# A change to a kernel

A Trainium2 kernel in Tile. Each change is traced through the code before it is run; then its result is given, and at the end why.

## The inputs

From the reference program:

~~~python
D_MODEL = 1024
BATCH = 1
SEQ = 256
DEPTH = 2
GRID_W = 64
CTX_LEN = 256
N_EVEN = (DEPTH + 1) // 2
N_ODD = DEPTH // 2
EPS = 1e-6
ADA_CHUNKS = 6
H_A = 8
Q_LORA = 256
KV_LORA = 128
NOPE_DIM = 64
ROPE_DIM = 32
QK_DIM = NOPE_DIM + ROPE_DIM
V_DIM = 64
ROPE_BASE = 10000.0
Q_BLOCK = 128
H_R = 8
DK_R = 64
DV_R = 64
RET_CHUNK = 128
RET_W = H_R * DK_R
MLA_IN = Q_LORA + KV_LORA + ROPE_DIM
IN_WIDTH = MLA_IN + 4 * RET_W
MIX_W = H_A * V_DIM + H_R * DV_R
S5_GROUP = 16
S5_GROUPS = D_MODEL // S5_GROUP
S5_STATE = 64
S5_CHUNK = 128
DT_MIN = 1e-3
DT_MAX = 1e-1
D_FF = 4 * D_MODEL
D_MIX = D_MODEL
POOL_WIDTH = D_MIX // 4
POOL_WINDOWS = (2, 4, 8, 16)
POOL_GROUP_DIM = POOL_WIDTH // len(POOL_WINDOWS)
NSA_WIDTH = D_MIX - POOL_WIDTH
N_Q_HEADS = 8
HEAD_DIM = NSA_WIDTH // N_Q_HEADS
N_KV_GROUPS = 2
HEADS_PER_GROUP = N_Q_HEADS // N_KV_GROUPS
KV_WIDTH = N_KV_GROUPS * HEAD_DIM
N_BRANCHES = 3
CMP_STRIDE = 16
CMP_BLOCK = 2 * CMP_STRIDE
SLC_BLOCK = 64
N_SELECT = 16
def setup_inputs(seed=0):
    out = dict(first_inputs(seed))
    for name, value in second_inputs(seed + 1).items():
        if name != "x":
            out[name + "_2"] = value
    return out
def setup_inputs(seed=0):
    import zlib
    import numpy as np
    out = dict(_drawn_inputs(seed))
    spreads = {}
    factors = {'norm1_g': 8.0,
     'norm2_g': 4.368,
     'mla_q_norm_g': 8.0,
     'mla_kv_norm_g': 8.0,
     'mla_qn_g': 8.0,
     'mla_kn_g': 8.0,
     's5_a_re_f': 64.0,
     's5_a_im_f': 40.112,
     's5_b_re_f': 53.896,
     's5_b_im_f': 58.088,
     's5_c_re_f': 54.288,
     's5_c_im_f': 56.384,
     's5_log_dt_f': 48.032,
     's5_a_re_b': 64.0,
     's5_a_im_b': 41.16,
     's5_b_re_b': 56.808,
     's5_b_im_b': 58.104,
     's5_c_re_b': 57.0,
     's5_c_im_b': 57.68,
     's5_log_dt_b': 48.416,
     'pool_scale_2': 22.99,
     'cmp_pos_k_2': 64.0,
     'cmp_pos_v_2': 41.588,
     'ln1_b_2': 3.453,
     'b_gate_2': 2.973,
     'cmp_k_w1_2': 3.662,
     'cmp_k_w2_2': 3.771}
    for name, (base, spread) in spreads.items():
        noise = np.random.default_rng([zlib.crc32(name.encode()), seed]).standard_normal(out[name].shape)
        drawn = base * np.exp(spread * noise) if base else spread * noise
        out[name] = jnp.asarray(drawn.astype(out[name].dtype))
    for name, factor in factors.items():
        out[name] = (out[name] * factor).astype(out[name].dtype)
    return out
~~~

## The kernel

This version passes the check below. Parts that the changes do not touch are left out, as marked.

~~~python
import math
from contextlib import ExitStack
import numpy as np
import concourse.bass as bass
import concourse.tile as tile
from concourse import mybir
F32 = mybir.dt.float32
F32R = mybir.dt.float32r
BF16 = mybir.dt.bfloat16
I32 = mybir.dt.int32
AF = mybir.ActivationFunctionType
OP = mybir.AluOpType
# ... lines 13 to 16 left out
S = 256
# ... lines 18 to 62 left out
class Vec:
    def __init__(self):
        self.cols, self.off, self.n = [], {}, 0
    def add(self, name, a):
# ... lines 67 to 72 left out
        self.cols.append(a)
# ... lines 74 to 76 left out
def _consts():
# ... lines 78 to 97 left out
    c.add("dd", d)
# ... lines 99 to 218 left out
    def add(n, a, b=None):
# ... lines 220 to 252 left out
class K:
    def __init__(s, tc, A, out, voff, coff, ctx, dbg=None):
        s.tc, s.nc, s.A, s.out, s.dbg = tc, tc.nc, A, out, dbg or {}
        s.voff, s.coff = voff, coff
        e = ctx.enter_context
        s.ctx = ctx
        s.const = e(tc.tile_pool(name="const", bufs=1))
        s.wraw = e(tc.tile_pool(name="wraw", bufs=4))
        s.whi = e(tc.tile_pool(name="whi", bufs=4))
        s.wlo = e(tc.tile_pool(name="wlo", bufs=4))
        s.sm = e(tc.tile_pool(name="sm", bufs=2))
        s.pp = e(tc.tile_pool(name="pp", bufs=8, space=PSUM))
        s.res = e(tc.tile_pool(name="res", bufs=1, side="right"))
# ... lines 266 to 271 left out
    def ps(s, shape=(128, 512)):
        return s.pp.tile(list(shape), F32, name="ps", tag="ps")
# ... lines 274 to 276 left out
    def mm(s, out, lhsT, rhs, start=True, stop=True):
        s.last = s.nc.tensor.matmul(out, lhsT, rhs, start=start, stop=stop)
        if s.hold:
            s.after(s.hold, s.last)
            s.hold = None
# ... lines 282 to 288 left out
    def v(s, name):
        o, n = s.voff[name]
        return s.vec[:, o:o + n]
# ... lines 292 to 296 left out
        raw = s.wraw.tile([128, UC], F32, name="raw", tag="raw")
# ... lines 298 to 300 left out
        for _ in range(n):
# ... lines 302 to 305 left out
        raw, w = s.raws.pop(i)
# ... lines 307 to 331 left out
    def fmul(s, ps, name, u, x, nk=KT, m=128):
        hi, lo = s.unit(name, u)
        for k in range(nk):
            o = slice(k * m, (k + 1) * m)
            s.mm3(ps, (hi[:, o], lo[:, o]), x[k], k == 0, k == nk - 1)
    def fmulg(s, outs, x, nk=KT, m=128, early=0):
# ... lines 338 to 340 left out
        for k in range(early):
            o = slice(k * m, (k + 1) * m)
            for (ps, _, _), (hi, lo) in zip(outs, w):
                s.mm3(ps, (hi[:, o], lo[:, o]), x[k], k == 0, k == nk - 1)
        for k in range(early, nk):
            o = slice(k * m, (k + 1) * m)
# ... lines 347 to 349 left out
        for (ps, _, _), (hi, _) in zip(outs, w):
            for k in range(early, nk):
                s.mm(ps, hi[:, k * m:(k + 1) * m], x[k][1], False, k == nk - 1)
    def raw_begin(s, units, g, cols, es=None):
        nc = s.nc
        s.exr = ExitStack()
        if es:
            s.exr.callback(es.close)
        xrp = s.exr.enter_context(s.tc.tile_pool(name="xr", bufs=1, side="right"))
        hi, lo = (xrp.tile([128, KT, S + 2], F32R, name="xr" + n) for n in "hl")
        for j, (c, f) in enumerate(cols):
            nc.scalar.activation(hi[:, :, S + j], c, AF.Copy, scale=f)
# ... lines 362 to 364 left out
        s.raw = []
        s.rawg = s.raw_mul(units)
    def raw_add(s, k, v):
        hi, lo, g = s.xr
        s.nc.scalar.activation(hi[:, k, 0:S], v, AF.Copy, scale=g[:, k:k + 1])
        s.nc.vector.scalar_tensor_tensor(lo[:, k, 0:S], in0=v, scalar=g[:, k:k + 1], in1=hi[:, k, 0:S],
                                         op0=OP.mult, op1=OP.subtract)
    def raw_mul(s, units):
        hi, lo, _ = s.xr
        for i in range(0, len(units), 2):
            w = [s.unit(*u) for u in units[i:i + 2]]
            ps = [s.ps([128, S + 2]) for _ in w]
            for k in range(KT):
                if i == 0 and k == KT - 1:
                    s.n_pool = POOL_UNITS
                for z, (a, b) in zip(ps, w):
                    o = slice(k * 128, (k + 1) * 128)
# ... lines 382 to 385 left out
        for _ in range(n if s.xr else 0):
# ... lines 387 to 395 left out
        V = nc.vector
# ... lines 397 to 403 left out
        V.scalar_tensor_tensor(qd(t), in0=n[0], scalar=c[:, 0:1], in1=qd(ps[:, 0:S]), op0=OP.mult, op1=OP.add)
        V.tensor_tensor(qd(t), qd(t), n[1], op=OP.mult)
# ... lines 406 to 417 left out
    def setup(s):
        nc = s.nc
        s.vec = s.const.tile(list(s.A["vec"].shape), F32, name="vec")
        o, _ = s.voff["lg"]
# ... lines 422 to 430 left out
        V = nc.vector
# ... lines 432 to 442 left out
        for hp in range(4):
            for a in range(2):
                nc.gpsimd.memset(s.selh[64 * a:64 * a + 64, hp, 2 * hp + a:24:8], 1.0)
# ... lines 446 to 454 left out
        for i in range(6):
            g, j = divmod(i, 3)
# ... lines 457 to 460 left out
    def ada_begin(s):
# ... lines 462 to 466 left out
        nc.scalar.activation(th, cT, AF.Tanh, scale=0.5)
# ... lines 468 to 476 left out
        ps = s.ps()
# ... lines 478 to 497 left out
    def ada_load(s, q):
        w = [s.r2(F32) for _ in range(KT)]
# ... lines 500 to 503 left out
        ps = s.ps([128, 128])
# ... lines 505 to 509 left out
    def ada_quarter(s, q, ps):
# ... lines 511 to 516 left out
        d = slice(2 * q, 2 * q + 2)
# ... lines 518 to 526 left out
    def colsum(s, out, sq, q, start, stop, rows=128, w=None):
# ... lines 528 to 537 left out
        ps = s.ps() if out is None else out
# ... lines 539 to 552 left out
        ps = s.ps()
# ... lines 554 to 562 left out
                sq = s.sq.tile([128, T2], F32, name="sq", tag="sq")
# ... lines 564 to 571 left out
    def modnorm_steps(s, mk, x, bc, halves, gs, sh, mt=None):
        nc = s.nc
        for k in range(KT):
            h, lw = mk(), mk()
            t = (mt or mk)(F32)
            for c0, c1, m in halves:
                nc.vector.scalar_tensor_tensor(t[:, c0:c1], in0=x[:, k, c0:c1], scalar=gs[:, k, m:m + 1],
                                               in1=bc[:, c0:c1], op0=OP.mult, op1=OP.mult)
                nc.scalar.activation(h[:, c0:c1], t[:, c0:c1], AF.Identity, bias=sh[:, k, m:m + 1])
            def low(k=k, h=h, lw=lw, t=t):
                for c0, c1, m in halves:
                    s.low = nc.vector.scalar_tensor_tensor(lw[:, c0:c1], in0=t[:, c0:c1], scalar=sh[:, k, m:m + 1],
                                                           in1=h[:, c0:c1], op0=OP.add, op1=OP.subtract)
# ... lines 585 to 587 left out
        for _, low in out:
            low()
        return [o for o, _ in out]
    def modnorm_raw(s, mk, x, st):
        nc = s.nc
        _, _, g = s.xr
# ... lines 594 to 598 left out
        out = [(mk(), mk()) for _ in range(KT)]
        def apply():
            for k, (h, w) in enumerate(out):
                t = s.sq.tile([128, S], F32, name="lt", tag="lt", bufs=4)
                nc.vector.scalar_tensor_tensor(t, in0=x[:, k, 0:S], scalar=g[:, k:k + 1], in1=bc[:, 0:S],
                                               op0=OP.mult, op1=OP.mult)
                nc.scalar.activation(h, t, AF.Identity, bias=sh[:, k:k + 1])
                nc.vector.scalar_tensor_tensor(w, in0=t, scalar=sh[:, k:k + 1], in1=h, op0=OP.add, op1=OP.subtract)
                yield
        s.lng = apply()
        return out
    def split(s, src, h, lw):
        s.nc.scalar.copy(h, src)
        s.nc.vector.tensor_tensor(lw, src, h, op=OP.subtract)
        return h, lw
    def layer0(s):
        nc, tc = s.nc, s.tc
        x = s.x0 = s.res.tile([128, KT, T2], F32, name="x0")
        for k in range(0, KT, 2):
            nc.sync.dma_start(x[:, k:k + 2], s.A["xT"][:, k:k + 2])
# ... lines 619 to 625 stand in the diff
            s.cst = {}
            s.l0_proj(es, mx, x, H2)
            ohl = s.l0_attn(mx)
            m = s.mod[0]
            st = s.ps([128, 128])
            s.wout0(ohl, range(4, KT))
            sa = s.r2(F32)
            for d in range(KT):
                if d < WO0:
                    ps = s.wo[d][1]
                else:
                    ps = s.ps()
                    s.fmul(ps, "wout", d, ohl)
                for c0, c1, mm_ in H2:
                    nc.vector.scalar_tensor_tensor(x[:, d, c0:c1], in0=ps[:, c0:c1],
                                                   scalar=m[:, 2, d, mm_:mm_ + 1], in1=x[:, d, c0:c1],
                                                   op0=OP.mult, op1=OP.add)
                sq = s.sq.tile([128, T2], F32, name="sq", tag="sq") if d else sa
                nc.scalar.activation(sq, x[:, d], AF.Square)
                s.colacc(st, sq, 128, d, (sa, sa))
            s.dump("xm0", x)
        with ExitStack() as es:
            s.mlp(0, x, T2, H2, s.fill0(es), st)
        s.dump("x0", x)
    def ret_decay(s, mx):
        nc = s.nc
        V = nc.vector
        lg, y, w, z = (s.sm.tile([128, 16], F32, name="lg" + n) for n in "abcd")
        nc.scalar.activation(y, s.v("lg"), AF.Exp, scale=math.log(2.0))
        s.after(s.q0, V.tensor_scalar(w, y, -1.0, 1.0, op0=OP.mult, op1=OP.add))
        V.tensor_scalar(lg, w, -1.0, 1.0, op0=OP.mult, op1=OP.add)
        V.tensor_scalar(z, lg, 0.0, None, op0=OP.is_equal)
        V.tensor_tensor(lg, lg, z, op=OP.add)
        V.reciprocal(lg, lg)
        nc.scalar.activation(w, w, AF.Ln)
        V.tensor_tensor(w, w, z, op=OP.subtract)
        V.tensor_tensor(lg, lg, w, op=OP.mult)
        s.lg = mx.tile([128, 3, 16], F32, name="lgv")
# ... lines 664 to 666 left out
    def l0_proj(s, es, mx, x, halves):
        nc, tc = s.nc, s.tc
        V = nc.vector
# ... lines 670 to 673 left out
        wq.append(s.ada_load(1))
# ... lines 675 to 678 left out
        bc = s.rms_bcast(x, T2, pre=lambda: qs.append(s.ada_product(wq[0])))
        bs = s.r2(F32)
# ... lines 681 to 683 left out
        norm = s.modnorm_steps(s.r2, x, bs, halves, gs, s.mod[0][:, 0])
# ... lines 685 to 687 left out
        def quarter(q):
            s.ada_quarter(q, qs.pop() if q == 0 else s.ada_product(wq[q]))
            d = slice(2 * q, 2 * q + 2)
            V.scalar_tensor_tensor(gs[:, d], in0=s.mod[0][:, 1, d], scalar=1.0,
                                   in1=gv[:, d].unsqueeze(2).to_broadcast([128, 2, 2]), op0=OP.add, op1=OP.mult)
            for _ in range(2):
                hl, low = next(norm)
                low()
                h.append(hl)
        quarter(0)
        s.q0 = s.low
        for q in range(4):
# ... lines 700 to 702 left out
            for k in range(2):
# ... lines 704 to 706 left out
                o = slice(k * 512, (k + 1) * 512)
# ... lines 708 to 712 left out
                o = slice(kk * 128, (kk + 1) * 128)
                for z, (a, b) in zip(pz, wz):
                    s.mm3(z, (a[:, o], b[:, o]), h[kk], kk == 0, kk == 7)
        for n in ("mc", "ms", "rc", "rs", "dd"):
            o, w = s.coff[n]
            s.cst[n] = mx.tile([128, w], F32, name="c_" + n)
            nc.sync.dma_start(s.cst[n], s.A["cst"][:, o:o + w])
        rc, rs = s.c("rc"), s.c("rs")
        zc = [s.r2(F32) for _ in range(3)]
        s.kr = s.r2(F32)
        R = slice(64, 96)
# ... lines 724 to 738 left out
            sq = s.sq.tile([128, T2], F32, name="sq", tag="sq")
            nc.scalar.activation(sq, zc[i], AF.Square)
            s.colsum(st[i // 2], sq, 128, i != 1, i >= 1)
        sq = s.sq.tile([128, T2], F32, name="sq", tag="sq")
        nc.scalar.activation(sq[R], s.kr[R], AF.Square)
        s.colsum(kst, sq[R], 128, True, False, w=s.sel8[R])
        vv = mx.tile([128, 2, 128], F32, name="cv", tag="cv", bufs=1)
        V.tensor_scalar(vv[:, 0], st[0], 1.0 / 256, EPS, op0=OP.mult, op1=OP.add)
        V.tensor_scalar(vv[:, 1], st[1], 1.0 / 128, EPS, op0=OP.mult, op1=OP.add)
        rr = s.rsqrt(vv, [128, 2, 128], "c", pool=mx)
        r3 = s.parts(mx, rr, [128, 2, 128])
        V.tensor_scalar(s.kr[R], s.kr[R], kg[R, 0:1], None, op0=OP.mult)
        t = s.sq.tile([128, S], F32, name="shf", tag="shf")
        V.stream_shuffle(t[R], s.kr[R, 0:S], SWAP)
        V.tensor_tensor(t[R], t[R], ms[R], op=OP.mult)
        V.tensor_tensor(s.kr[R, 0:S], s.kr[R, 0:S], mc[R], op=OP.mult)
        V.tensor_tensor(s.kr[R, 0:S], s.kr[R, 0:S], t[R], op=OP.add)
        s.rv = []
        for t in range(4):
            mu = s.sm.tile([128, 8], F32, name="rvm", tag="rvm")
            p3 = pv[t].rearrange("p (h e) -> p h e", h=8)
            V.tensor_reduce(mu, p3, axis=AX.X, op=OP.add)
            V.tensor_scalar(mu, mu, 1.0 / 64, None, op0=OP.mult)
            rv = s.r2(F32)
            V.tensor_tensor(rv.rearrange("p (h e) -> p h e", h=8), p3,
                            mu.unsqueeze(2).to_broadcast([128, 8, 64]), op=OP.subtract)
            s.rv.append(rv)
        s.ret_decay(mx)
        s.s5_prologue()
        slab = es.enter_context(tc.tile_pool(name="slabq", bufs=9))
        s.rq, s.rk, s.sg = [], [], []
        for i in range(4, 12):
            ps = s.ps()
            s.fmul(ps, "win", i, h)
            f = 1.0 if i % 2 == 0 else 0.125
            dst = s.r2(F32)
            (s.rq if i % 2 == 0 else s.rk).append(dst)
            nc.scalar.activation(dst, ps, AF.Copy, scale=f)
            sh = s.sq.tile([128, S], F32, name="shf", tag="shf")
            V.stream_shuffle(sh, dst[:, 0:S], SWAP)
            nc.gpsimd.tensor_tensor(sh, sh, rs, op=OP.mult)
            V.tensor_tensor(dst[:, 0:S], dst[:, 0:S], rc, op=OP.mult)
            V.tensor_tensor(dst[:, 0:S], dst[:, 0:S], sh, op=OP.add)
            if i == 5:
                bq = s.colbcast3(r3[:, 0])
                bk = s.colbcast3(r3[:, 1])
                zs = []
                for n in range(3):
                    g = s.v("qng")[:, n:n + 1] if n < 2 else s.v("kvng")
                    V.scalar_tensor_tensor(zc[n], in0=zc[n], scalar=g, in1=(bk if n == 2 else bq),
                                           op0=OP.mult, op1=OP.mult)
                    zs.append(s.split(zc[n], s.r2(), s.r2()))
        uq = [s.unit("wuq", k) for k in range(2)]
        s.ka = []
        qst = s.ps([128, 128])
        s.qa = [slab.tile([128, T2], F32, name="slabq", tag="slabq") for _ in range(8)]
        def turn(q):
            t = s.sq.tile([128, S], F32, name="shf", tag="shf")
# ... lines 797 to 800 left out
        for i in range(6):
            g, j = divmod(i, 3)
            ps = s.ps()
            o = slice(i * 128, (i + 1) * 128)
# ... lines 805 to 807 left out
            sq = s.sq.tile([128, T2], F32, name="sq", tag="sq")
            nc.scalar.activation(sq, ps, AF.Square)
            V.tensor_scalar(q[:96], ps[:96], qg[:96, 0:1], None, op0=OP.mult)
            nc.scalar.activation(q4[32 * j:32 * j + 32], ps[96:128], AF.Copy, scale=qg[96:128, 1 + j:2 + j])
# ... lines 812 to 816 left out
        for hp in range(4):
            ps = s.ps()
            o = slice(hp * 128, (hp + 1) * 128)
            s.mm3(ps, (kh[:, o], kl[:, o]), zs[2], True, True)
            sq = s.sq.tile([128, T2], F32, name="sq", tag="sq")
            nc.scalar.activation(sq, ps, AF.Square)
            for a in range(2):
                k_ = s.r2(F32)
                s.ka.append(k_)
                r = slice(64 * a, 64 * a + 64)
                V.tensor_scalar(k_[:64], ps[r], kg[r, a:a + 1], None, op0=OP.mult)
                nc.gpsimd.tensor_copy(k_[R], s.kr[R])
            s.colsum(kst, sq, 128, False, hp == 3, w=s.selh[:, hp])
        s.va = []
        for t in range(4):
# ... lines 832 to 836 left out
            va = s.r2(F32)
            nc.scalar.copy(va, ps)
            s.va.append(va)
        vv = mx.tile([128, 2, 128], F32, name="cv", tag="cv", bufs=1)
        V.tensor_scalar(vv[:, 0], kst, 1.0 / 96, EPS, op0=OP.mult, op1=OP.add)
        V.tensor_scalar(vv[:, 1], qst, 1.0 / 96, EPS, op0=OP.mult, op1=OP.add)
        rr = s.rsqrt(vv, [128, 2, 128], "c", pool=mx)
        def gates(ts):
            for t in ts:
# ... lines 846 to 848 left out
                nc.scalar.activation(th, ps, AF.Tanh, scale=0.5)
                sg = s.r2(F32) if t < 3 else slab.tile([128, T2], F32, name="slabq", tag="slabq")
                V.scalar_tensor_tensor(sg, in0=th, scalar=1.0, in1=ps, op0=OP.add, op1=OP.mult)
                s.sg.append(sg)
        gates(range(2))
        pt = s.ps([128, 4, 32])
        nc.tensor.transpose(pt.rearrange("p j h -> p (j h)"), rr[:, 1], s.ident)
        s.rqs = mx.tile([128, 4, 8], F32, name="rqs")
        V.tensor_scalar(s.rqs, pt[:, :, 0:8], 96.0 ** -0.5, None, op0=OP.mult)
        r3 = s.parts(mx, rr[:, 0], [128, 128])
        for t in (2, 3):
            for hd in range(4 * t - 8, 4 * t - 4):
                bc = s.colbcast3(r3, hd, 96)
                V.tensor_tensor(s.ka[hd][:96], s.ka[hd][:96], bc[:96], op=OP.mult)
            gates((t,))
    def wout0(s, ohl, ks):
        for k in ks:
            o = slice(k * 128, k * 128 + 128)
            for (hi, lo), ps in s.wo:
                s.mm3(ps, (hi[:, o], lo[:, o]), ohl[k], k == 0, k == KT - 1)
    def l0_attn(s, mx):
        nc, tc = s.nc, s.tc
# ... lines 871 to 905 stand in the diff
                for a in range(2):
                    h = 2 * hp + a
                    sw, n = sws.pop((h, jt))
                    s.mm(po[64 * a:64 * a + 64, :n], s.rv[jt][:, h * 64:(h + 1) * 64], sw[:, :n], q == 0, q == 3)
            sq = s.sq.tile([128, T2], F32, name="sq", tag="sq")
            nc.scalar.activation(sq, po, AF.Square)
            V.tensor_tensor(s.sg[hp], po, s.sg[hp], op=OP.mult)
            s.colsum(st, sq, 128, hp == 0, hp == 3, w=s.selh[:, hp])
        def mla_score(h, t):
            n, k0 = (T2, 0) if t < 2 else (S, S)
            ps = s.ps()
            s.mm(ps[:, :n], s.qa[h][:96, t * 128:(t + 1) * 128], s.ka[h][:96, k0:k0 + n])
            m = s.sm.tile([128, 4], F32, name="mxv", bufs=6)
            V.tensor_reduce(m[:, 0:1], ps[:, :n], axis=AX.X, op=OP.max)
            rc_ = s.rqs[:, t, h:h + 1]
            V.tensor_scalar(m[:, 1:2], m[:, 0:1], rc_, -1.0, op0=OP.mult, op1=OP.mult)
            pe = s.r2(F32)
            nc.scalar.activation(pe[:, :n], ps[:, :n], AF.Exp, bias=m[:, 1:2], scale=rc_, accum_out=m[:, 2:3])
            V.reciprocal(m[:, 3:4], m[:, 2:3])
            V.tensor_scalar(pe[:, :n], pe[:, :n], m[:, 3:4], None, op0=OP.mult)
            sc[h, t] = pe, n
        def mla_tr(h, t):
            pe, n = sc.pop((h, t))
            nj = n // 128
            if t in (0, 2):
                pts[h, t // 2] = [s.r2(F32) for _ in range(nj // 2)]
            ptp = s.ps([128, 4, 128])
            for j in range(nj):
                nc.tensor.transpose(ptp[:, j], pe[:, j * 128:(j + 1) * 128], s.ident)
            i0 = (t % 2) * 128
            for i, p in enumerate(pts[h, t // 2]):
                cp = V.tensor_copy if i else nc.scalar.copy
                cp(p.rearrange("p (j i) -> p j i", j=2)[:, :, i0:i0 + 128], ptp[:, 2 * i:2 * i + 2])
        def mla_pv(hp):
            po = s.ps()
            for g, js in ((0, range(4)), (1, (2, 3))):
                for q, j in enumerate(js):
                    for a in range(2):
                        h = 2 * hp + a
                        p = pts[h, g][q // 2][:, (q % 2) * S:(q % 2) * S + S]
                        s.mm(po[64 * a:64 * a + 64, g * S:(g + 1) * S], s.va[j][:, h * 64:(h + 1) * 64], p,
                             q == 0, q == len(js) - 1)
            ohl[hp] = s.split(po, s.r2(), s.r2())
        items = [(h, t) for h in range(8) for t in range(4)]
# ... lines 950 to 963 stand in the diff
            j = i - LAG - 2
            if 0 <= j < len(items) and j % 8 == 7:
                ret_pv(j // 8)
                mla_pv(j // 8)
            if i % 2:
                next(ada, None)
        for _ in ada:
            pass
        vv = s.sm.tile([128, 128], F32, name="nv", tag="nv", bufs=1)
        V.tensor_scalar(vv, st, 1.0 / 64, EPS, op0=OP.mult, op1=OP.add)
        rr = s.parts(mx, s.rsqrt(vv, [128, 128], "n128"), [128, 128])
        s.wo = [(s.unit("wout", d), s.ps()) for d in range(WO0)]
        s.wout0(ohl, range(4))
        for hp in range(4):
            bc = s.ps()
            for j in range(4):
                for a in range(2):
                    h = 2 * hp + a
                    s.mm(bc[64 * a:64 * a + 64, j * 128:(j + 1) * 128],
                         s.oh3[:, j, h:h + 1].to_broadcast([128, 64]), rr)
            V.scalar_tensor_tensor(s.sg[hp], in0=s.sg[hp], scalar=0.5, in1=bc, op0=OP.mult, op1=OP.mult)
            ohl[4 + hp] = s.split(s.sg[hp], s.r2(), s.r2())
        return ohl
    def mlp(s, l, x, T, halves, fill=iter(()), st=None):
        nc, tc = s.nc, s.tc
        m = s.mod[l]
        with ExitStack() as es:
            s.sq = es.enter_context(tc.tile_pool(name="sqm", bufs=2))
            s.xrp = es.enter_context(tc.tile_pool(name="xrm", bufs=1)) if l else None
            hb = es.enter_context(tc.tile_pool(name="hid", bufs=5 if l == 0 else 32))
            eh = ExitStack()
            hp = eh.enter_context(tc.tile_pool(name="hm", bufs=16))
            mk = lambda: hp.tile([128, T], F32R, name="hm", tag="hm")
# ... lines 997 to 1004 left out
            for c in range(32 // nf):
                hid = []
                for f in range(nf):
# ... lines 1008 to 1016 left out
                    elif l == 0 and c == 0 and f < 2:
                        if f == 0:
                            first = [s.ps() for _ in range(2)]
                            s.fmulg([(z[:, :T], f"m1_{l}", i) for i, z in enumerate(first)], h)
# ... lines 1021 to 1024 left out
                    r = s.sq.tile([128, T], F32, name="sq", tag="sq")
                    nc.scalar.activation(r[:, :T], ps[:, :T], AF.Relu, bias=cb)
# ... lines 1027 to 1030 left out
                    hid.append(s.split(q[:, :T], a, b))
                if c == 32 // nf - 1:
# ... lines 1033 to 1035 left out
                    if l:
                        s.xp = s.ctx.enter_context(tc.tile_pool(name="xp", bufs=1, side="right"))
                        s.xs = []
                    else:
# ... lines 1040 to 1042 left out
                        s.s5cp = s.s5g.enter_context(tc.tile_pool(name="s5cp", bufs=8, side="right"))
                        s.s5cs = {}
                if l == 0:
                    if c == 7:
                        s.oq = es.enter_context(tc.tile_pool(name="oq", bufs=1))
                    prep = s.s5_prep(x, c == 7)
                    for d in range(0, KT, 2):
# ... lines 1050 to 1060 left out
                        for i, f in at:
                            o = (i * 4 + f) * 128
                            s.mm3(ps[i][:, :T], (hi[:, o:o + 128], lo[:, o:o + 128]), hid[f], f == 0, f == nf - 1)
                            if f == nf - 1:
                                for c0, c1, mi in halves:
                                    nc.vector.scalar_tensor_tensor(x[:, d + i, c0:c1], in0=ps[i][:, c0:c1],
                                                                   scalar=m[:, 5, d + i, mi:mi + 1],
                                                                   in1=x[:, d + i, c0:c1], op0=OP.mult, op1=OP.add)
# ... lines 1069 to 1071 left out
                for d in range(KT if l else 0):
# ... lines 1073 to 1078 left out
                    for c0, c1, mi in halves:
                        nc.vector.scalar_tensor_tensor(x[:, d, c0:c1], in0=ps[:, c0:c1], scalar=m[:, 5, d, mi:mi + 1],
                                                       in1=x[:, d, c0:c1], op0=OP.mult, op1=OP.add)
                    nc.gpsimd.tensor_scalar(x[:, d, S:T2], x[:, d, 0:S], ALPHA, None, op0=OP.mult)
                    s.xs.append(s.split(x[:, d, 0:S], *(s.xp.tile([128, S], F32R, name=f"x{n}{d}", tag=f"x{n}{d}")
# ... lines 1084 to 1087 left out
    def fill0(s, es):
        yield from s.s5_tables(es)
    def s5_prologue(s):
        nc, tc = s.nc, s.tc
        V = nc.vector
# ... lines 1093 to 1098 left out
        with tc.tile_pool(name="s5p", bufs=1) as tp:
# ... lines 1100 to 1111 left out
            nc.scalar.activation(dt, s.v("sdt"), AF.Exp)
            s.after(s.q0, V.tensor_tensor(zr, dt, are, op=OP.mult))
            tt(zi, dt, aim, OP.mult)
            nc.scalar.activation(th, zr, AF.Tanh, scale=0.5)
            nc.scalar.activation(b, zr, AF.Exp)
# ... lines 1117 to 1126 left out
            nc.scalar.activation(hs, zi, AF.Sin, scale=0.5)
# ... lines 1128 to 1194 left out
            f, w = slice(0, 64), slice(64, 128)
# ... lines 1196 to 1203 left out
    def s5_tables(s, es):
# ... lines 1205 to 1210 left out
        tp = e2.enter_context(tc.tile_pool(name="s5t", bufs=1, side="right"))
        tp2 = e2.enter_context(tc.tile_pool(name="s5u", bufs=1, side="right"))
        V = nc.vector
# ... lines 1214 to 1225 left out
        live = {}
        yield
        def rotations(u):
            us = slice(8 * u, 8 * u + 8)
# ... lines 1230 to 1232 left out
            for k in range(6):
                n = 1 << k
                t1 = tp2.tile([128, 2, 8, n], F32, name="t1", tag="t1")
                t2 = tp2.tile([128, 2, 8, n], F32, name="t2", tag="t2")
                sh = [128, 2, 8, n]
                tt(t1, R[:, :, :, 0:n], un[:, k, 0, us].unsqueeze(1).unsqueeze(3).to_broadcast(sh), OP.mult)
                tt(t2, R[:, ::-1, :, 0:n], un[:, k, 1:3, us].unsqueeze(3).to_broadcast(sh), OP.mult)
                tt(R[:, :, :, n:2 * n], t1, t2, OP.add)
            nc.sync.dma_start(s.s5r[u].rearrange("p c g n -> p (c g n)"), R.rearrange("p c g n -> p (c g n)"))
        def elementwise(u, f):
            if f == 0:
# ... lines 1244 to 1247 left out
                bb = tp2.tile([128, 2, 8, 32], F32, name="bb", bufs=2)
                G.memset(bb, 0.0)
                cw = tp2.tile([128, 2, 8, 9, 16], F32, name="cw", bufs=2)
                live[u] = [bt, ct, bb, cw, {}]
            bt, ct, bb, cw, ws = live[u]
            gs = slice(4 * f, 4 * f + 4)
            us = slice(8 * u + 4 * f, 8 * u + 4 * f + 4)
# ... lines 1255 to 1257 left out
            br, bi = bb[:, 0, gs, 0:16], bb[:, 1, gs, 0:16]
# ... lines 1259 to 1278 left out
            t1 = tp2.tile(S4, F32, name="t1", tag="t1")
            t2 = tp2.tile(S4, F32, name="t2", tag="t2")
            wr = tp2.tile(S4, F32, name="wr", bufs=2)
            wi = tp2.tile(S4, F32, name="wi", bufs=2)
            tt(t1, pb(0), bb_(br), OP.mult)
            tt(t2, pb(1), bb_(bi), OP.mult)
            tt(wr, t1, t2, OP.subtract)
            tt(t1, pb(0), bb_(bi), OP.mult)
            tt(t2, pb(1), bb_(br), OP.mult)
            tt(wi, t1, t2, OP.add)
            ws[f] = wr, wi
        def matrices(u, f):
            bt, ct, bb, cw, ws = live[u]
            wt = tp2.tile([128, 2, 4, 128], F32, name="wt")
            for c, x in enumerate(ws.pop(f)):
# ... lines 1294 to 1300 left out
            for d in range(2):
                r = slice(64 * d, 64 * d + 64)
                for c in range(2):
                    for q in range(4):
                        g = 4 * f + q
                        s.mm(ps[d][32 * q:32 * q + 32], bb[r, c, g],
# ... lines 1307 to 1316 left out
            if f:
                for d in range(2):
                    r = slice(64 * d, 64 * d + 64)
# ... lines 1320 to 1335 left out
        s.s5op = s.s5o.enter_context(tc.tile_pool(name="s5o", bufs=4, side="right"))
        s.s5e = ExitStack()
        s.s5kp = s.s5e.enter_context(tc.tile_pool(name="s5k", bufs=2, side="right"))
        s.s5f = ExitStack()
        s.s5wp = s.s5f.enter_context(tc.tile_pool(name="s5wp", bufs=4, side="right"))
# ... lines 1341 to 1351 left out
    def s5_prep(s, x, on):
# ... lines 1353 to 1358 left out
        ps = s.ps([128, 8, KT, 2])
# ... lines 1360 to 1374 left out
        def turn(d):
            if d % 2 == 0:
                s.s5ot.append(s.s5op.tile([128, 8, 16, 8], F32, name="s5ot"))
            r = slice(64 * (d % 2), 64 * (d % 2) + 64)
# ... lines 1379 to 1381 left out
            for j, cpy in enumerate((nc.scalar.copy, nc.vector.tensor_copy)):
                cpy(s.s5ot[d // 2][r, :, :, j::2].rearrange("c g h a -> c (g h) a"),
                    pt[64 * j:64 * j + 64].rearrange("c a x -> c x a"))
        for d in range(KT):
            sq = s.sq.tile([128, T2], F32, name="sq", tag="sq") if d else acc
            for h in (slice(0, S), slice(S, T2)) if d == KT - 1 else (slice(0, T2),):
# ... lines 1388 to 1390 left out
            for c0, c1, mi in ((0, S, 0), (S, T2, 1)):
                nc.vector.tensor_scalar(o[:, :, c0 // 8:c1 // 8], pj(x[:, d, c0:c1]), gs[:, d, mi:mi + 1], None, op0=OP.mult)
# ... lines 1393 to 1409 left out
    def s5_load_r(s, i):
        R = s.s5wp.tile([128, 2, 8, 64], F32, name="s5R", bufs=3)
        s.nc.sync.dma_start(R.rearrange("p c g n -> p (c g n)"), s.s5r[i].rearrange("p c g n -> p (c g n)"))
        s.s5rs.append(R)
# ... lines 1414 to 1430 left out
    def layer1(s):
        nc, tc = s.nc, s.tc
        V = nc.vector
# ... lines 1434 to 1436 left out
        es = ExitStack()
        up = es.enter_context(tc.tile_pool(name="s5up", bufs=4))
        yp = es.enter_context(tc.tile_pool(name="s5yp", bufs=1))
# ... lines 1440 to 1443 left out
        zp = es.enter_context(tc.tile_pool(name="s5z", bufs=2))
        vv = s.sm.tile([128, 128], F32, name="nv", tag="nv", bufs=1)[:, 0:8]
        V.tensor_scalar(vv, s.s5st[:, 0], 1.0 / D, EPS, op0=OP.mult, op1=OP.add)
        V.scalar_tensor_tensor(vv, in0=s.s5st[:, 1], scalar=1.0 / D, in1=vv, op0=OP.mult, op1=OP.add)
        rt = s.rsqrt(vv, [128, 8], "n8")
        def norm(p):
            for j in range(8):
                z = ot[p][:, :, :, j]
                if p == 0 and j % 2:
                    V.tensor_scalar(z, z, rt[:, j:j + 1], None, op0=OP.mult)
                else:
                    nc.scalar.activation(z, z, AF.Copy, scale=rt[:, j:j + 1])
        def prep(p):
            norm(p)
            uk = up.tile([128, 8, 2, 64], F32, name="s5u")
            for gh in range(2):
                pu = s.ps([128, 4, 128])
                gq = slice(4 * gh, 4 * gh + 4)
# ... lines 1462 to 1469 left out
        for b in range(2):
            M = yp.tile([128, 8, 64], F32, name=f"s5M{b}")
            G.memset(M[:, :, 0:1], 0.0)
            mt.append(M)
        X = {}
        def post(i, Y, R, gs, E):
            n = gs.stop - gs.start
            q = slice(31, 63)
# ... lines 1478 to 1481 left out
            for c, op in enumerate((OP.subtract, OP.add)):
                E.tensor_tensor(p1[:, c], p1[:, c], p2[:, c], op=op)
            f, b = slice(0, 64), slice(64, 128)
            nc.scalar.copy(X[i][f, :, gs], p1[f])
            nc.scalar.copy(X[i][b, :, gs], p1[b, :, :, ::-1])
        def scan(i):
            R = s.s5rs.pop(0)
            Z = zp.tile([128, 2, 8, 64], F32, name="s5Z")
# ... lines 1490 to 1500 left out
            for f in range(2):
# ... lines 1502 to 1509 left out
                gs = slice(4 * f, 4 * f + 4)
                t1 = Z[:, :, gs]
                t2 = zp.tile([128, 2, 4, 64], F32, name="s5t2", bufs=T2B)
                V.tensor_tensor(t1, ps, R[:, 0, gs].unsqueeze(1).to_broadcast([128, 2, 4, 64]), op=OP.mult)
                V.tensor_tensor(t2, ps[:, ::-1], R[:, 1, gs].unsqueeze(1).to_broadcast([128, 2, 4, 64]), op=OP.mult)
                for c, op in enumerate((OP.add, OP.subtract)):
                    E = G if (f, c) in Z_POOL and i < 7 else V
                    E.tensor_tensor(Z[:, c, gs], t1[:, c], t2[:, c], op=op)
# ... lines 1518 to 1520 left out
            if i < 7:
                turn(Z, slice(0, 8))
                post(i, Z, R, slice(0, 8), G)
# ... lines 1524 to 1528 left out
        def output(i0, f):
# ... lines 1530 to 1540 left out
            cs = slice(64 * f, 64 * f + 64)
# ... lines 1542 to 1568 left out
        hp = es2.enter_context(tc.tile_pool(name="s5h", bufs=1, side="right"))
        hl = [(hp.tile([128, S], F32R, name=f"s5h{k}"), hp.tile([128, S], F32R, name=f"s5l{k}")) for k in range(KT)]
        for hf in range(2):
            for jb in range(2):
# ... lines 1573 to 1576 left out
                for q in range(4):
                    h, lw = hl[4 * hf + q]
                    cs = slice(128 * jb, 128 * jb + 128)
                    s.split(pt[:, :, q], h[:, cs].rearrange("p (j c) -> p j c", j=4),
                            lw[:, cs].rearrange("p (j c) -> p j c", j=4))
        gh = hp.tile([128, KT], F32, name="s5gh")
        V.tensor_scalar(gh, m[:, 2, :, 0], 0.5, None, op0=OP.mult)
        st = s.ps([128, 64])
        sa = hp.tile([128, S], F32, name="s5sa")
        for d in range(KT):
# ... lines 1587 to 1592 left out
            th = hp.tile([128, S], F32, name="s5th", bufs=2)
            nc.scalar.activation(th, pz[1], AF.Tanh, scale=0.5)
# ... lines 1595 to 1598 left out
            sq = hp.tile([128, S], F32, name="s5sq", bufs=2) if d else sa
# ... lines 1600 to 1605 left out
        es.close()
        s.dump("xm1", x[:, :, 0:S])
        s.mlp(1, x, S, [(0, S, 0)], st=st)
        s.dump("x1", x[:, :, 0:S])
    def layernorm(s, pool, r, st, l, i):
        nc = s.nc
        V = nc.vector
# ... lines 1613 to 1621 left out
        V.tensor_tensor(m2, mu, mu, op=OP.mult)
        V.tensor_tensor(vv, vv, m2, op=OP.subtract)
# ... lines 1624 to 1635 left out
        def apply():
            for k in range(KT):
# ... lines 1638 to 1641 left out
                nc.scalar.activation(h, t, AF.Identity, bias=b[:, k:k + 1])
# ... lines 1643 to 1661 left out
        sq = s.racc[1] if d == 0 else s.sq.tile([128, S], F32, name="rsq", tag="sq")
# ... lines 1663 to 1669 left out
    def ffn(s, l, f, x, ax):
        nc, tc = s.nc, s.tc
        r = s.rs
        with ExitStack() as es:
            hb = es.enter_context(tc.tile_pool(name=f"hid{l}{f}", bufs=1))
            hid = []
            raw = RAW if s.xr else 0
            for i in range(22):
                if 2 * i < raw:
                    pg, pu = (s.raw_get(n) for n in (2 * i, 2 * i + 1))
                    for z, c in (pg, pu):
                        nc.scalar.activation(z, z, AF.Identity, bias=c)
# ... lines 1682 to 1684 left out
                else:
                    pg, pu = s.ps([128, S]), s.ps([128, S])
                    s.fmulg([(z, f"f{f}gu_{l}", 2 * i + n) for n, z in enumerate((pg, pu))], x, early=KT)
# ... lines 1688 to 1690 left out
                nc.scalar.activation(th, pg, AF.Tanh, scale=0.5)
                nc.vector.scalar_tensor_tensor(th, in0=th, scalar=1.0, in1=pg, op0=OP.add, op1=OP.mult)
                nc.vector.scalar_tensor_tensor(th, in0=th, scalar=0.5, in1=pu, op0=OP.mult, op1=OP.mult)
                hid.append(s.split(th, hb.tile([128, S], F32R, name=f"hdh{i}"), hb.tile([128, S], F32R, name=f"hdl{i}")))
# ... lines 1695 to 1698 left out
            for d in range(KT):
                ps = s.ps([128, S])
                for j in range(22):
# ... lines 1702 to 1704 left out
                    o = slice(e % 8 * 128, e % 8 * 128 + 128)
# ... lines 1706 to 1708 left out
    def finish_begin(s, ax, i):
        nc = s.nc
        if i == 0:
            p = s.ctx.enter_context(s.tc.tile_pool(name="fin", bufs=1, side="right"))
# ... lines 1713 to 1717 left out
        n, a = divmod(i, 2)
# ... lines 1719 to 1722 left out
    def finish(s, hid):
        nc = s.nc
        V = nc.vector
        for n in range(2):
            ps = [s.ps() for _ in range(2)]
            cs = slice(512 * n, 512 * n + 512)
# ... lines 1729 to 1733 left out
            def sums(a):
                r = s.fin[a][:, cs]
                V.scalar_tensor_tensor(r, in0=ps[a], scalar=0.5, in1=r, op0=OP.mult, op1=OP.add)
                nc.scalar.activation(s.fsq, r, AF.Square, scale=math.sqrt(D), accum_out=s.fst[:, a, 2 + n:3 + n])
                V.tensor_reduce(s.fst[:, a, n:n + 1], r, axis=AX.X, op=OP.add)
            late = []
            for u in range(11):
                w = s.unit("f2d_1", 11 * n + u)
                products(0, u, w)
                if n and u >= 11 - FIN_LATE:
                    late.append((u, w))
# ... lines 1745 to 1754 left out
    def finish_norm(s, a):
        nc = s.nc
        V = nc.vector
# ... lines 1758 to 1760 left out
        V.scalar_tensor_tensor(w, in0=u, scalar=u, in1=q, op0=OP.mult, op1=OP.subtract)
# ... lines 1762 to 1765 left out
        for c0, c1, e in FIN_CUT:
            z, g, b = r[:, c0:c1], s.fgb[:, 0, c0:c1], s.fgb[:, 1, c0:c1]
            if e:
                nc.scalar.activation(z, z, AF.Identity, bias=t[:, 7:8])
                nc.gpsimd.tensor_tensor(z, z, g, op=OP.mult)
                nc.scalar.activation(z, z, AF.Copy, scale=rs[:, 0:1])
# ... lines 1772 to 1775 left out
            nc.sync.dma_start(s.out[a, :, c0:c1], z)
    def hybrid(s, l, x, ax):
        nc, tc = s.nc, s.tc
        r = s.rs
        V = nc.vector
        with ExitStack() as es:
            n1 = es.enter_context(tc.tile_pool(name=f"n1{l}", bufs=1))
# ... lines 1783 to 1790 left out
            n4 = es.enter_context(tc.tile_pool(name=f"n4{l}", bufs=1))
            ec = ExitStack()
            n3 = ec.enter_context(tc.tile_pool(name=f"n3{l}", bufs=1))
# ... lines 1794 to 1797 left out
            def proj(i, ps=None):
# ... lines 1799 to 1801 left out
                g, j = divmod(i, 3)
                f = 1.0 if g < 2 else 96.0 ** -0.5
                raw = isinstance(ps, tuple)
                for h, rows, src in ((j, slice(0, 96), slice(0, 96)), (3, slice(32 * j, 32 * j + 32), slice(96, 128))):
# ... lines 1806 to 1811 left out
                    if raw:
                        nc.scalar.activation(dst[rows], ps[0][src], AF.Identity, bias=ps[1][src])
                    else:
                        nc.scalar.activation(dst[rows], ps[src], AF.Copy, scale=f)
# ... lines 1816 to 1827 left out
            n5 = es.enter_context(tc.tile_pool(name=f"n5{l}", bufs=1))
            n2 = es.enter_context(tc.tile_pool(name=f"n2{l}", bufs=3))
# ... lines 1830 to 1839 left out
            def cmp_soft(a):
# ... lines 1841 to 1846 left out
                mx = n2.tile([128, 2, 4], F32, name="cmx", bufs=1)
                V.tensor_tensor(e, sc, s.cneg.unsqueeze(2).to_broadcast(w), op=OP.add)
                V.tensor_reduce(mx, e, axis=AX.X, op=OP.max)
                V.tensor_tensor(e, e, mx.unsqueeze(3).to_broadcast(w), op=OP.subtract)
                nc.scalar.activation(e, e, AF.Exp)
                V.tensor_tensor(e, e, s.cm.unsqueeze(2).to_broadcast(w), op=OP.mult)
                V.tensor_reduce(mx, e, axis=AX.X, op=OP.add)
                V.tensor_scalar(mx, mx, 1e-30, None, op0=OP.max)
                V.reciprocal(mx, mx)
                V.tensor_tensor(mx, mx, g4[:, :, 4 * a:4 * a + 4, 0], op=OP.mult)
                V.tensor_tensor(pc[:, :, a, :, 0:15], e, mx.unsqueeze(3).to_broadcast(w), op=OP.mult)
# ... lines 1858 to 1863 left out
            def score(h, t):
# ... lines 1865 to 1873 left out
                for b in range(2):
                    nc.scalar.activation(e[:, b], ps[:, b], AF.Exp, bias=m[:, 1, b:b + 1], accum_out=m[:, 2, b:b + 1])
# ... lines 1876 to 1895 left out
            def pv(j):
                po = s.ps([128, S])
                for n in range(5):
                    for q in range(4):
                        h, part = divmod(4 * j + q, 3)
                        g, c0 = h // 4, 32 * part
                        p0, p1 = pts[h]
                        out = po[32 * q:32 * q + 32]
                        if n == 0:
                            o32 = 32 * (h % 4)
                            s.mm(out, vcm[o32:o32 + 15, g, c0:c0 + 32], pct[o32:o32 + 15, g], True, False)
                            continue
                        b, k = divmod(n - 1, 2)
                        v = va[:, k, b * 192 + g * 96 + c0:b * 192 + g * 96 + c0 + 32]
# ... lines 1910 to 1913 left out
                ohl.append(s.split(po, n5.tile([128, S], F32R, name=f"noh{j}"), n5.tile([128, S], F32R, name=f"nol{j}")))
# ... lines 1915 to 1917 left out
            def wout(k1):
                if not wo:
                    wo.extend((s.unit(f"no_{l}", d), s.ps([128, S])) for d in range(2))
                    wo.append(0)
                for k in range(wo[2], k1):
                    o = slice(k * 128, k * 128 + 128)
# ... lines 1924 to 1931 left out
            for u in range(4):
                wh, wl = s.unit(f"nt_{l}", u)
                for t in range(2):
                    for k in range(2):
                        kk_ = 2 * u + k
                        o = slice(k * 408, (k + 1) * 408)
# ... lines 1938 to 1949 left out
            nc.scalar.activation(gt, gt, AF.Tanh, scale=0.5)
            V.tensor_scalar(gt, gt, 0.5, 0.5, op0=OP.mult, op1=OP.add)
            s.n_pool = POOL_ATT
            for i in range(len(items) + LAG + 2):
# ... lines 1954 to 1963 left out
                for a, i0 in enumerate(CMP_AT):
# ... lines 1965 to 1982 left out
            for d in range(KT):
# ... lines 1984 to 1987 left out
                else:
                    ps = s.ps([128, S])
                    hi, lo = s.unit(f"no_{l}", d)
                    for k in range(8):
                        o = slice(k * 128, k * 128 + 128)
# ... lines 1993 to 1995 left out
    def compress_in(s, n3, cx, kcv):
        out = []
        for i in range(2):
# ... lines 1999 to 2006 left out
            out.append(b)
        return out
    def compress(s, n1, n3, cw, cx, blk):
        nc = s.nc
        V = nc.vector
# ... lines 2012 to 2015 left out
        for i in range(2):
# ... lines 2017 to 2020 left out
            y4.append(n3.tile([128, 96], F32, name=f"cq{i}"))
# ... lines 2022 to 2024 left out
        for i in range(2):
# ... lines 2026 to 2033 left out
            nc.scalar.activation(z, z, AF.Tanh, scale=math.sqrt(2.0 / math.pi))
            V.scalar_tensor_tensor(y, in0=z, scalar=1.0, in1=y, op0=OP.add, op1=OP.mult)
            ys.append(y)
# ... lines 2037 to 2042 left out
        nc.scalar.activation(kcm[:, :, 0:15], p2[:96, :, 0:15], AF.Copy, scale=0.5)
# ... lines 2044 to 2047 left out
        nc.scalar.activation(vcm, p2, AF.Copy, scale=0.5)
        yield kcm, vcm
    def pool_sums(s, pool, l):
        nc = s.nc
        V = nc.vector
        PAD = 16
        out = []
        for n in range(2):
# ... lines 2056 to 2061 left out
            nc.scalar.activation(u[:, PAD:], ps, AF.Identity, bias=cb)
            def add(o, i, sh, rows=slice(0, 128)):
                V.tensor_tensor(o[rows, PAD:], i[rows, PAD:], i[rows, PAD - sh:PAD + S - sh], op=OP.add)
            hr = slice(64, 128)
# ... lines 2066 to 2073 left out
            out.append(b[:, PAD:])
        return out
    def pool_mix(s, n5, l, sums, pw):
        psc = s.v("psc").rearrange("p (l k) -> p l k", l=2)[:, l]
        ohl = []
        for n in range(2):
# ... lines 2080 to 2083 left out
            ohl.append(s.split(o, n5.tile([128, S], F32R, name=f"plh{n}"), n5.tile([128, S], F32R, name=f"pll{n}")))
        return ohl
    def block2(s):
        nc, tc = s.nc, s.tc
        x0 = s.x0
        e = s.ctx.enter_context
        s.xrp = e(tc.tile_pool(name="xrn", bufs=1))
        s.sq = e(tc.tile_pool(name="sq2", bufs=3))
        cp = e(tc.tile_pool(name="c2", bufs=1))
# ... lines 2093 to 2132 left out
~~~

## The check

Each version is built for the chip and then run in the instruction-level simulator with its race detector on. The run must end, and the outputs must be finite and agree with the reference within bounds. A version can fail by a data race, a semaphore race, a deadlock, NaN or inf, wrong values, a read of memory that it has not written, or a refusal by the build. The simulator fills memory that was never written with NaN and refuses most reads of bytes that still belong to an earlier tile. Tile gives a tile its slot at its first write; tiles of one tag take their slots in the order in which the code first writes them, while other ready work may be reordered; a deadlock over slots is found when the kernel is built. The race detector takes semaphore waits and drains, with what follows from them, as order. Queue order serves between TensorE's matmuls and transposes, except in the row-tile case below; on another engine it does not order a compute instruction's write after an earlier compute instruction's read, whatever the distance. It also counts as data races, when nothing orders them, two engines on one PSUM bank and 32-partition quadrant, reads included; two matmuls from different row tiles of one tiling mode into one bank and quadrant; and two Pool instructions in which different Q7 cores both read or both write the same 16 partitions, the cores being counted from each operand's start partition. A wait on an engine's compute instruction covers its earlier compute instructions. Most reads of SBUF or PSUM bytes last written under another tensor's name are refused, padding included.

## Change 1, to the kernel above

~~~diff
--- before.py
+++ after.py
@@ -619,7 +619,7 @@
         s.ada_begin()
         H2 = [(0, S, 0), (S, T2, 1)]
         with ExitStack() as es:
-            slab = es.enter_context(tc.tile_pool(name="slab", bufs=43))
+            slab = es.enter_context(tc.tile_pool(name="slab", bufs=38))
             mx = es.enter_context(tc.tile_pool(name="mx", bufs=1))
             s.sq = es.enter_context(tc.tile_pool(name="sq0", bufs=2))
             s.r2 = lambda dt=F32R: slab.tile([128, T2], dt, name="slab", tag="slab")
@@ -871,35 +871,34 @@
         V = nc.vector
         ohl = [None] * 8
         dd = s.c("dd")
-        dj = lambda jt: dd[:, 128 * (1 - jt):128 * (1 - jt) + S]
         st = s.ps([128, 128])
         sc, pts, tbs, sws = {}, {}, {}, {}
         def ret_table(h):
             lf, lb = s.lg[:, 0, h:h + 1], s.lg[:, 0, 8 + h:9 + h]
             nb = s.lg[:, 1, 8 + h:9 + h]
             bf, bb = s.lg[:, 2, h:h + 1], s.lg[:, 2, 8 + h:9 + h]
-            tbs[h] = []
-            for jt in range(2):
-                tb = s.r2(F32)
-                t1 = s.sq.tile([128, S], F32, name="rt1", tag="shf")
-                t2 = s.sq.tile([128, S], F32, name="rt2", tag="rt2")
-                V.tensor_scalar(t1, dj(jt), lf, None, op0=OP.mult)
-                V.scalar_tensor_tensor(t1, in0=dj(jt), scalar=nb, in1=t1, op0=OP.mult, op1=OP.min)
-                nc.scalar.activation(tb[:, S:], t1, AF.Exp)
-                nc.scalar.activation(tb[:, 0:S], dj(jt), AF.Exp, scale=lf, bias=bf)
-                nc.scalar.activation(t2, dj(jt), AF.Exp, scale=nb, bias=bb)
-                nc.gpsimd.tensor_tensor(tb[:, 0:S], tb[:, 0:S], t2, op=OP.add)
-                tbs[h].append(tb)
-        def ret_score(h, jt):
-            hp, a = divmod(h, 2)
-            r = slice(64 * a, 64 * a + 64)
+            tb = tbs[h] = mx.tile([128, 2, 384], F32, name="rtab", bufs=3)
+            t1, t2 = (s.sq.tile([128, 384], F32, name="rt" + n, tag="rt" + n, bufs=1) for n in "12")
+            V.tensor_scalar(t1, dd, lf, None, op0=OP.mult)
+            V.scalar_tensor_tensor(t1, in0=dd, scalar=nb, in1=t1, op0=OP.mult, op1=OP.min)
+            nc.scalar.activation(tb[:, 1], t1, AF.Exp)
+            nc.scalar.activation(tb[:, 0], dd, AF.Exp, scale=lf, bias=bf)
+            nc.scalar.activation(t2, dd, AF.Exp, scale=nb, bias=bb)
+            nc.gpsimd.tensor_tensor(tb[:, 0], tb[:, 0], t2, op=OP.add)
+        def ret_score(hp, jt):
             n = T2 if jt >= 2 else S
-            ps = s.ps()
-            s.mm(ps[:, :n], s.rk[hp][r, jt * 128:(jt + 1) * 128], s.rq[hp][r, :n])
-            sw = s.r2(F32)
-            tab = tbs[h][jt - 2] if jt >= 2 else tbs[h][jt][:, S:]
-            V.tensor_tensor(sw[:, :n], ps[:, :n], tab, op=OP.mult)
-            sws[h, jt] = sw, n
+            c0 = 128 * (1 - jt % 2)
+            pss = [s.ps() for _ in range(2)]
+            for a, ps in enumerate(pss):
+                r = slice(64 * a, 64 * a + 64)
+                s.mm(ps[:, :n], s.rk[hp][r, jt * 128:(jt + 1) * 128], s.rq[hp][r, :n])
+            for a, ps in enumerate(pss):
+                h = 2 * hp + a
+                sw = s.r2(F32)
+                tab = tbs[h][:, 2 - n // S:, c0:c0 + S]
+                v = lambda z: z[:, :n].rearrange("p (b i) -> p b i", i=S)
+                V.tensor_tensor(v(sw), v(ps), tab, op=OP.mult)
+                sws[h, jt] = sw, n
         def ret_pv(hp):
             po = s.ps()
             for q, jt in enumerate((2, 3, 0, 1)):
@@ -950,14 +949,15 @@
         LAG = 3
         ada = s.ada_steps(0, (1, 2))
         ret_table(0)
+        ret_table(1)
         for i in range(len(items) + LAG + 3):
             if i < len(items):
                 h, t = items[i]
                 mla_score(h, t)
-                jt = (2, 3, 0, 1)[t]
-                ret_score(h, jt)
-                if t == 1 and h < 7:
-                    ret_table(h + 1)
+                if i % 2 == 0:
+                    ret_score(h // 2, (2, 3, 0, 1)[i % 8 // 2])
+                if i % 8 in (1, 7) and i < 24:
+                    ret_table(i // 8 * 2 + 2 + i % 8 // 7)
             j = i - LAG
             if 0 <= j < len(items):
                 mla_tr(*items[j])
~~~

### Trace

1. Hunks in order.
 - Pool `slab` goes from 43 to 38 slots of [128, 512] F32/F32R.
 - `dj` goes.
 - `ret_table(h)` writes one `rtab` [128, 2, 384] tile (pool `mx`, bufs=3) instead of two slab tiles. `t1` and `t2` become [128, 384], tags `rt1` and `rt2`, bufs=1.
 - `ret_score(hp, jt)` handles two heads, with two `ps` banks and two slab tiles `sw`.
 - The loop calls `ret_score` on even i and `ret_table` at i%8 in (1, 7), after tables 0 and 1 up front.

2. Space. Slab frees 5*2048 = 10240 B. `rtab` adds 3*3072 = 9216. `rt1` and `rt2` add 3072, and the old `rt2` pair frees 2048. `shf` stays for the projections. The net is 9216 + 3072 - 2048 - 10240 = 0 B, so the total is unchanged.

3. Do the table values match? The old windows began at 128 and 0 with width 256, which covers columns 0 to 384 of `dd`. Old `tb[:, 0:S]` (the sum) is now block 0, and old `tb[:, S:]` (the min) is block 1. For jt=2, n=512: `2 - n // S` = 0, both blocks, c0=128, as `dj(0)`. For jt=1, n=256: block 1, c0=0, as `dj(1)`. The shapes [128, 2, 256] and [128, 1, 256] match `v(sw)`. Every byte read has been written.

4. Table rotation over 3 slots. i=1 builds 2, i=7 builds 3, i=9 builds 4, then 15, 17 and 23 build 5, 6 and 7. Table 3 takes table 0's slot, last read at i=6. Table 4 takes table 1's, also last read at i=6. Table 7 takes table 4's, last read at i=22, and is used from i=24. This rotation closes.

5. Engines and banks. The two matmuls use rows 0-63 and 64-127, which are different row tiles, but each has its own bank. The multiply has one PSUM input and one SBUF input. Pool's add touches SBUF only. `(2,3,0,1)[i % 8 // 2]` gives all four jt per pair, and h//2 = i//8. No race appears.

6. Do 38 slab slots suffice? At the loop's start these are live: rq and rk 8, `ka` 8, `va` 4, `rv` 4, `sg` 3 (the fourth is in `slabq`), together 27. The loop adds one `pe` per item (freed by its transposes at i+3), the `sw` tiles (freed by `ret_pv(0)`, coded at i=12), and `pts` (2 tiles at t=0, 1 at t=2, freed by `mla_pv(0)`). In code order at i=12: 11 fixed + 5 `ka` + 6 rq/rk + 14 `sw` + 4 `pe` + 8 `pts` = 48. That exceeds 38, so only work run ahead can save it.

7. The old code also exceeded its count: 22 + 13 `sw` + 2 tables + 4 `pe` + 8 `pts` = 49 against 43. Run-ahead is bounded by the 8 `ps` banks, whose first writes follow code order. `st` takes its bank only at its first write, inside `ret_pv(0)`, so all 8 serve. Old walk at its tightest: 22 base, 4 tables, `sw` 0-9, `pe` 9 and 6 `pts` make 43. Banks hold ms10, r10, ms11, r11, ptp8, ms12, r12 and ptp9. Transpose 9 frees `pe` 9, `pe` 10 takes the slot, ms10's bank frees, `po` of `ret_pv(0)` gets it, and 8 `sw` are released. The old count just fits, which agrees with its passing.

8. New walk, slots in use (msK is the score bank, rA and rB the pair's banks, ptpK the transpose bank).
 - After i=3: base 26, 3 `pe`, 4 `sw`, 2 `pts` = 35.
 - i=4: `pe` and two `sw` give 38, transpose 1 frees one, 37. i=5: `pe` 38, transpose 2 frees one, one `pts`, 38.
 - i=6: transpose 3 frees `pe` 3, `pe` 6 takes it. Running ahead, transpose 4 frees `pe` 4 and ms7 frees `ka` 1, so both `sw` fit; pair 0's rq and rk go, 36.
 - i=7: `pe` 7 gives 37, transpose 5 frees `pe` 5, two `pts` give 38.
 - i=8: transpose 6 frees `pe` 6 and `pe` 8 takes it. State: base 23, `pe` 7 and 8, 8 `sw`, 5 `pts` = 38.

9. Continue from there. Banks: rA8, rB8, ms9, ptp6, ms10, rA10, rB10, ptp7 = 8. Transpose 7 frees `pe` 7 for the first `sw` of i=8, and rA8's bank frees. ms11 takes it and frees `ka` 2, which serves the second `sw`. ptp8 takes rB8's bank and frees `pe` 8, `pe` 9 takes that slot, and ms9's bank frees for ms12. Slots now: base 22, `pe` 9, 10 `sw`, 5 `pts` = 38.

10. The next slab tile is the `pts` of item (1, 2), transposed at i=9. Banks hold ptp6, ms10, rA10, rB10, ptp7, ms11, ptp8, ms12: all 8.
 - ptp6 and ptp7 wait for that `pts`.
 - ms10 and ms11 wait for `pe` 10 and 11, later in slab order. rA10 and rB10 wait for `sw` tiles, ptp8 for its own `pts`, and ms12 for `pe` 12.
 - `pe` 9 would be freed by ptp9, which comes after rA12 and rB12 in bank order, with no bank free. `ka` 3 needs ms15. The `sw` of pair 0 need `po`, later still.
 Every slot waits on a bank and every bank on a slot: a closed cycle.

11. Can left-out lines help? The `ada` steps may use banks or slots, which only tightens this. In `l0_proj`, `h` 16 + rq/rk 8 + `rv` 4 + `ka` 8 + `va` 4 + `sg` 3 = 43 also exceeds 38. There the gate matmuls could run ahead and free `h`. The gates' lines are left out, so that place stays open and is not needed.

12. Weighing. Indices, values, space, banks and table rotation hold. The change lowers the i=12 demand by only one (49 to 48), while five slots go. The slab and PSUM cycle near i=9 to 12 depends on slot order rather than timing, so the forecast is a deadlock found when the kernel is built.

Verdict before the run: it deadlocks (chance of passing: 17 in 100).

### Result

The version deadlocked.

~~~text
DeadlockException: Deadlock detected!
Tile rtab_2276 (needed by I-2282, InstActivation from kernel.py::885) is waiting for a slot of tag 'rtab' (without tag= or offset=, a tile's tag is its name) of pool 'mx' (bufs=3); all of that tag's slots are held by rtab_1902, rtab_2039, rtab_2098.
Tile rt2_2348 (needed by I-2353, InstActivation from kernel.py::886) is waiting for a slot of tag 'rt2' (without tag= or offset=, a tile's tag is its name) of pool 'sq0' (bufs=1); all of that tag's slots are held by rt2_2278.
Tile rt1_2347 (needed by I-2349, InstTensorScalarPtr from kernel.py::882) is waiting for a slot of tag 'rt1' (without tag= or offset=, a tile's tag is its name) of pool 'sq0' (bufs=1); all of that tag's slots are held by rt1_2277.
Tile raw_2294 (needed by I-2295, InstDMACopy from kernel.py::298) is waiting for a slot of tag 'raw' (without tag= or offset=, a tile's tag is its name) of pool 'wraw' (bufs=4); all of that tag's slots are held by raw_2159, raw_2163, raw_2238, raw_2242.
Tile slab_2107 (needed by I-2111, InstTensorCopy from kernel.py::937) is waiting for a slot of tag 'slab' (without tag= or offset=, a tile's tag is its name) of pool 'slab' (bufs=38); all of that tag's slots are held by slab_1212, slab_1250, slab_1288, slab_1326, slab_1364, slab_1402, slab_1591, slab_1604, slab_1607, slab_1620, slab_1623, slab_1634, slab_1640, slab_1646, slab_1652, slab_1699, slab_1734, slab_1800, slab_1889, slab_1891, slab_1933, slab_1935, slab_1946, slab_1947, slab_1976, slab_1978, slab_1996, slab_2022, slab_2024, slab_2048, slab_2049, slab_2078, slab_2080, slab_2094, slab_8 [cut]
Tile ps_2176 (needed by I-2178, InstMatmult from kernel.py::278) is waiting for a slot of tag 'ps' (without tag= or offset=, a tile's tag is its name) of pool 'pp' (bufs=8); all of that tag's slots are held by ps_2108, ps_2120, ps_2129, ps_2130, ps_2137, ps_2141, ps_2152, ps_2167.
[cut]
~~~

## Trying a fix

Step 10 found this cycle: `slab_2107`, the `pts` tile of item (1, 2), finds `slab` (bufs=38) full, while `ps_2176`, the bank of i=12's `ret_score`, finds all 8 `ps` banks held. The slot list is cut. Pair 0's eight `sw` must go before i=12.

~~~diff
--- before.py
+++ after.py
@@ -962,7 +962,8 @@
             if 0 <= j < len(items):
                 mla_tr(*items[j])
+            if i < len(items) and i % 8 == 7:
+                ret_pv(i // 8)
             j = i - LAG - 2
             if 0 <= j < len(items) and j % 8 == 7:
-                ret_pv(j // 8)
                 mla_pv(j // 8)
             if i % 2:
~~~

All `sw` of a pair exist by i%8 = 6, so `ret_pv` at i%8 = 7 needs no new slab tile and leaves 31 in use after i=7. At i=12 demand reaches 40, but `ptp` 9 and the matmuls of `mla_pv(0)` free one `pe` and six `pts`. Later pairs need two fewer. Space is unchanged. `st` holds its bank from i=7, leaving seven; left-out `ada` steps and a hidden second fault are the risk. Chance of passing: 80 in 100.

The patched version passed the check.

The run confirms that 38 `slab` slots and 8 banks suffice once `ret_pv` is at i%8 = 7; the counts 31 and 40 are not printed by it, and the patched version was not run on a chip. The patch cures the fault. Its price is that `st` holds one bank from `ret_pv(0)` at i=7 instead of at i=12; from there on it held that bank before as well. "must go before i=12" is too strong: more slots or fewer early `sw` could also break the cycle. No other printed place needs mending.

## Why change 1 failed

The deciding rule comes from the check's text: tiles of one tag are first written in code order, so neither a slab tile nor a bank can overtake an earlier one of its tag. Before the change, 43 slots and one `sw` per item let transpose 9 run ahead and bring `ret_pv(0)` its bank. The waits for `rtab`, `rt1`, `rt2` and `raw` are likely consequences.

On a chip. The build stops while the instructions are being ordered, so no program exists and nothing reaches a chip.

The trace in hindsight. The trace's forecast of a deadlock was right, and steps 9 and 10 decided it. The walk of step 8 recounts correctly, as do the 49 and 48 of steps 6 and 7. Step 11 left the `l0_proj` demand of 43 open because the gate lines are left out. The results settle it: the build got past that place with 38 slots, and the patched version passed with the same count. The tightest old walk in step 7 fits the passing kernel, but no run prints it.

To carry over. When a Tile change shrinks a shared tag or issues its tiles in pairs earlier, walk slab slots and PSUM banks together in first-write order up to the first instruction that frees a batch. A peak above `bufs` is survivable only while the freeing work can run ahead with the slots and banks that it needs. Where the batch's inputs are complete earlier, the freeing work can be placed there in the code.
